# A change to a kernel

A Trainium2 kernel in Tile for eight cores. Each change is traced through the code before it is run; then its result is given, and at the end why.

## The inputs

From the reference program:

~~~python
D_MODEL = 1024
BATCH = 1
SEQ = 1024
DEPTH = 2
A_HEAD_DIM = 64
A_WIDTH = D_MODEL // 2
A_HEADS = A_WIDTH // A_HEAD_DIM
A_DECAY_LORA = 32
A_ICLR_LORA = 32
A_COLS = 4 * A_WIDTH + A_DECAY_LORA + A_ICLR_LORA
A_GN_EPS = 64e-5
B_HEAD_DIM = 64
B_WIDTH = D_MODEL // 2
B_HEADS = B_WIDTH // B_HEAD_DIM
B_KV_HEADS = 2
B_GROUP = B_HEADS // B_KV_HEADS
B_KV_WIDTH = B_KV_HEADS * B_HEAD_DIM
B_COLS = 2 * B_WIDTH + 2 * B_KV_WIDTH
WINDOW = 128
BLOCK = 128
REL_BUCKETS = 32
REL_MAX_DIST = 128
C_KEY_DIM = 128
C_VAL_DIM = 128
C_HEADS = D_MODEL // C_KEY_DIM
C_WIDTH = C_HEADS * C_VAL_DIM
C_COLS = 4 * C_WIDTH
CHUNK = 64
NORM_EPS = 1e-6
NEG_INF = -1e30
kernel_name = 'hybrid_rwkv7_swa_hgrn2_trunk'
_drawn_inputs = setup_float32
def setup_float32(seed: int = 0) -> dict:
    key = jax.random.key(0)
    ks = jax.random.split(key, 23)
    def nrm(k, shape, scale):
        return jax.random.normal(k, shape, jnp.float32) * scale
    def gain(k, n):
        return 1.0 + nrm(k, (n,), 0.05)
    return {
        'x': nrm(ks[0], (BATCH, SEQ, D_MODEL), 1.0),
        'rel_bias_table': nrm(ks[1], (REL_BUCKETS, B_HEADS), 0.5),
        'lower_bounds': nrm(ks[2], (DEPTH, C_HEADS * C_KEY_DIM), 0.1),
        'l0_pre_norm': gain(ks[3], D_MODEL),
        'l0_post_norm': gain(ks[4], D_MODEL),
        'l0_w_in': nrm(ks[5], (D_MODEL, A_COLS + B_COLS), D_MODEL ** -0.5),
        'l0_w_out': nrm(ks[6], (A_WIDTH + B_WIDTH, D_MODEL), (A_WIDTH + B_WIDTH) ** -0.5),
        'a_mu': jax.random.uniform(ks[7], (A_COLS,), jnp.float32),
        'a_w0': jax.random.uniform(ks[8], (A_WIDTH,), jnp.float32, minval=-6.0, maxval=1.0),
        'a_w2': nrm(ks[9], (A_DECAY_LORA, A_WIDTH), 0.1),
        'a_a0': nrm(ks[10], (A_WIDTH,), 0.5),
        'a_a2': nrm(ks[11], (A_ICLR_LORA, A_WIDTH), A_ICLR_LORA ** -0.5),
        'a_k_k': 0.85 + nrm(ks[12], (A_WIDTH,), 0.05),
        'a_k_a': gain(ks[13], A_WIDTH),
        'a_r_k': nrm(ks[14], (A_HEADS, A_HEAD_DIM), 0.1),
        'a_ln_w': gain(ks[15], A_WIDTH),
        'a_ln_b': nrm(ks[16], (A_WIDTH,), 0.01),
        'b_sinks': nrm(ks[17], (B_HEADS,), 1.0),
        'l1_pre_norm': gain(ks[18], D_MODEL),
        'l1_post_norm': gain(ks[19], D_MODEL),
        'l1_w_in': nrm(ks[20], (D_MODEL, C_COLS), D_MODEL ** -0.5),
        'l1_w_out': nrm(ks[21], (C_WIDTH, D_MODEL), C_WIDTH ** -0.5),
        'c_norm_w': gain(ks[22], C_VAL_DIM),
    }
def setup_float32(seed=0):
    import zlib
    import numpy as np
    out = dict(_drawn_inputs(seed))
    spreads = {}
    factors = {'lower_bounds': 7.187, 'a_ln_b': 6.51, 'b_sinks': 8.0}
    for name, (base, spread) in spreads.items():
        noise = np.random.default_rng([zlib.crc32(name.encode()), seed]).standard_normal(out[name].shape)
        drawn = base * np.exp(spread * noise) if base else spread * noise
        out[name] = __import__('jax').numpy.asarray(drawn.astype(out[name].dtype))
    for name, factor in factors.items():
        out[name] = (out[name] * factor).astype(out[name].dtype)
    return out
def setup_inputs():
    return {k: jnp.asarray(v).astype(jnp.bfloat16) for k, v in setup_float32(0).items()}
~~~

## The kernel

This version passes the check below. Parts that the changes do not touch are left out, as marked.

~~~python
import math
import numpy as np
import ml_dtypes
import concourse.bass as bass
import concourse.tile as tile
from concourse import mybir
from concourse.libnrt import PhysicalAddress, get_dma_mask_from_physical, logical_to_physical_core_id
BF = mybir.dt.bfloat16
F32 = mybir.dt.float32
ALU = mybir.AluOpType
AF = mybir.ActivationFunctionType
AX = mybir.AxisListType.X
ET = mybir.EngineType
ALLC = ("core_a", "core_b", "hbm")
GROUPS = [list(range(8))]
LSET = "natural_log_exp_and_others"
SSET = "silu_and_others"
NEG = -1e30
def input_shard_spec():
    v = (ALLC,)
    return {
        "x": (None, ALLC, None),
# ... lines 23 to 35 left out
def _bucket(d):
    big = 16 + (np.log(np.maximum(d, 1).astype(np.float32) / np.float32(16))
                / np.float32(math.log(8.0)) * np.float32(16)).astype(np.int32)
    return np.where(d < 16, d, np.minimum(big, 31))
# ... lines 40 to 75 left out
def kernel(tc, ins, outs):
    nc = tc.nc
    V, S, P, T = nc.vector, nc.scalar, nc.gpsimd, nc.tensor
# ... lines 79 to 82 left out
    e2dram = nc.dram_tensor("e2scratch", [512], BF)
    from contextlib import ExitStack
    with ExitStack() as es:
# ... lines 86 to 91 left out
        def ps(shape, dt=F32):
            _n[0] += 1
            return psp.tile(shape, dt, tag="bank", name=f"ps{_n[0]}")
        def pa(shape, dt=F32):
            _n[0] += 1
            return psa.tile(shape, dt, tag="abank", name=f"pa{_n[0]}")
        cur = [cp]
        def sb(shape, dt=BF, name=None, tag=None):
            _n[0] += 1
            kw = {"tag": tag} if tag else {}
            return cur[0].tile(shape, dt, name=(name or "t") + str(_n[0]), **kw)
        def order(first, then):
            tc.add_manual_dep(then.ins, first.ins.name,
                              mybir.DependencyInfo(mybir.DependencyClass.NoSync, mybir.DependencyReason.DATA),
                              reason="table order")
# ... lines 107 to 112 left out
        def C(k):
            o, n = coff[k]
            return cm[:, o:o + n]
# ... lines 116 to 119 left out
        LORA, GR, GK, GV, GG, GQ, GGB = range(7)
        W0 = sb([128, 8, 7, 64], BF, "W0")
        WKV = sb([128, 8, 256], BF, "WKV")
        rows = sb([16, 2, 64], BF, "rows")
        def dup(ap):
            return ap.unsqueeze(0).unsqueeze(0).to_broadcast([1, 2, 64])
# ... lines 126 to 162 left out
        EPS, GEPS = kc[:, 0:1], kc[:, 1:2]
# ... lines 164 to 170 left out
        T.transpose(out=prA_ps[:], in_=rowsA[0:8, :], identity=ident[0:8, 0:8])
        prA = sb([128, 8], F32, "prA")
        V.tensor_copy(prA[:], prA_ps[:])
        def rms_fin(ss, name):
            r = sb([128, 1], F32, name + "r")
            S.activation(r[:], ss, AF.Ln, scale=1.0 / 1024, bias=EPS)
            e = S.activation(r[:], r[:], AF.Exp, scale=-0.5)
            return r, e
        def norm_T(src, r, pw, name):
            xns = []
            for q in range(2):
                xn = cp.tile([128, 512], BF, name=f"{name}n{q}", tag=f"xn{q}")
                V.tensor_scalar(xn[:], src[:, q * 512:q * 512 + 512], r[:], None, op0=ALU.mult)
                xns.append(xn)
            return [norm_Tq(xns[q], q, pw, name) for q in range(2)]
        def norm_Tq(xn, q, pw, name, split=False):
            tp = ps([128, 4, 128], BF)
            for k in range(4):
                T.transpose(out=tp[:, k, :], in_=xn[:, k * 128:k * 128 + 128], identity=ident)
            h = cp.tile([128, 4, 128], BF, name=f"{name}T{q}", tag=f"hT{q}")
            nd = 2 if split else (4 if q == 0 else 0)
            if nd:
                V.tensor_tensor(h[:, 0:nd], tp[:, 0:nd], pw[:, q * 4:q * 4 + nd].unsqueeze(2).to_broadcast([128, nd, 128]),
                                op=ALU.mult)
            for k in range(nd, 4):
                S.activation(h[:, k], tp[:, k], AF.Copy, scale=pw[:, q * 4 + k:q * 4 + k + 1])
            return h
        def allgather2(src, name):
            dst = [hp.tile([128, 8, 512], BF, name=f"{name}{q}", tag=f"H{q}") for q in range(2)]
            with tc.collective(replica_groups=GROUPS, shared_outs=[d[:] for d in dst], sems=2) as cc:
                incs = [cc.remote_dma_broadcast_einops(dst[q][:], src[q][:].rearrange("p k t -> p (k t)"),
                                                       remote_sem=cc.sems[q], repeat="R p f -> S p R f")
                        for q in range(2)]
                for q in range(2):
                    cc.wait_inc(cc.sems[q], incs[q], acquire=[dst[q][:]])
            v = [d[:].rearrange("p s (k t) -> p s k t", k=4) for d in dst]
            return dst, lambda k, s: v[k // 4][:, s, k % 4, :]
        def alltoall(src, name):
            dst = sb([128, 8, 128], BF, name)
            with tc.collective(replica_groups=GROUPS, shared_outs=[dst[:]], sems=1) as cc:
                (recv,) = cc.sems
                inc = cc.remote_dma_broadcast_einops(dst[:], src.rearrange("p (s f) -> p s f", s=8),
                                                     remote_sem=recv, rearrange="R p S f -> S p R f")
                cc.wait_inc(recv, inc, acquire=[dst[:]])
            return dst
        def warm(src, n):
            p = pa([128, 512])
            for i in range(n):
                T.matmul(p[:], lhsT=ident, rhs=src, start=(i == 0), stop=(i == n - 1))
            return p
        cur[0] = layer0.enter_context(tc.sbuf_pool(name="l0p", bufs=1))
        ngt = sb([128, 128], BF, "ngt")
# ... lines 223 to 226 left out
        P.memset(Hs[:, :, 0:64], 0.0)
        Ms = sb([128, 9, 128], BF, "Ms")
        P.memset(Ms[:, 0, :], 0.0)
        junk = sb([128, 1024], BF, "junk")
        ssx = sb([128, 1], F32, "ssx")
# ... lines 232 to 236 left out
        HS = [slice(0, 64), slice(64, 128)]
# ... lines 238 to 247 left out
        for g in range(2):
            kp0 = ps([128, 128])
            for k in range(8):
                for h in range(2):
                    T.matmul(kp0[HS[h], :], lhsT=WKV[:, k, g * 64:g * 64 + 64], rhs=hT0[k // 4][:, k % 4, :],
                             start=(k == 0), stop=(k == 7))
            V.tensor_copy(kvsend[:, g * 4:g * 4 + 4, 0:128], kp0[:].unsqueeze(1).to_broadcast([128, 4, 128]))
            S.activation(kvsend[:, g * 4:g * 4 + 4, 128:192],
                         vp0[:, g * 64:g * 64 + 64].unsqueeze(1).to_broadcast([128, 4, 64]), AF.Copy, scale=0.5)
        Hd = [hp.tile([128, 8, 512], BF, name=f"H0{q}", tag=f"H{q}") for q in range(2)]
        LG = sb([128, 8, 128], BF, "LG")
        KV = sb([128, 8, 192], BF, "KV")
# ... lines 260 to 271 left out
        T.matmul(e2p[:, 0:384], lhsT=tabc[:], rhs=oh[:], start=True, stop=True)
        S.activation(e2s[:], e2p[:], AF.Copy)
        nc.sync.dma_start(out=e2dram[0:384].unsqueeze(0), in_=e2s[:])
        base = e2dram[0:256]
        nc.sync.dma_start(out=btile[:], in_=bass.AP(tensor=base.tensor, offset=base.offset, ap=[[1, 128], [1, 256]]))
        wps = warm(hT0[0][:].rearrange("p k t -> p (k t)"), 13)
        pr_ps = pa([128, 16], BF)
        T.transpose(out=pr_ps[:, 0:9], in_=rows[0:9].rearrange("r a b -> r (a b)"), identity=ident[0:9, 0:9])
        prm = cp.tile([128, 16], F32, name="prm")
        V.tensor_copy(prm[:, 0:9], pr_ps[:, 0:9])
        def prc(i):
            return prm[:, i:i + 1]
        omu = sb([128, 8], F32, "omu")
        V.tensor_scalar(omu[:, 0:5], prm[:, 0:5], -1.0, 1.0, op0=ALU.mult, op1=ALU.add)
        dmu = sb([128, 2, 128], BF, "dmu")
        V.tensor_scalar(dmu[:, 0], ident, omu[:, 3:4], None, op0=ALU.mult)
        V.tensor_scalar(dmu[:, 1], ident, prm[:, 3:4], None, op0=ALU.mult)
        V.tensor_copy(lw[64:128], lw[0:64])
        hb = sb([128, 8], F32, "hb")
        V.tensor_scalar(hb[:, 0:2], prm[:, 5:7], 0.5, None, op0=ALU.mult)
        V.tensor_scalar(hb[:, 2:3], prc(8), 0.5, None, op0=ALU.mult)
        V.tensor_scalar(hb[:, 3:4], prc(8), -0.5, 1.0, op0=ALU.mult, op1=ALU.add)
        dmv = sb([128, 2, 128], BF, "dmv")
        P.tensor_scalar(dmv[:, 0], ident, omu[:, 2:3], None, op0=ALU.mult)
        P.tensor_scalar(dmv[:, 1], ident, prm[:, 2:3], None, op0=ALU.mult)
        prB = cp.tile([128, 16], F32, name="prB")
# ... lines 298 to 300 left out
        def late_params():
            p = pa([128, 16], BF)
            T.transpose(out=p[:, 0:14], in_=rows1[0:14, :], identity=ident[0:14, 0:14])
            S.activation(prB[:, 0:14], p[:, 0:14], AF.Copy)
            P.tensor_scalar(hb[:, 4:7], prB[:, 11:14], 0.5, None, op0=ALU.mult)
            P.tensor_copy(rkc[:], hb[:, 4:5])
            P.tensor_scalar(cen[:], C("bones"), -1.0 / 64, None, op0=ALU.mult)
            P.tensor_tensor(cen[:], cen[:], ident, op=ALU.add)
        wout0 = cp.tile([128, 8, 1024], BF, name="wout0")
        wp0 = cp.tile([128, 1024], BF, name="wp0")
        W1 = cp.tile([128, 8, 4, 128], BF, name="W1")
        wout1 = cp.tile([128, 8, 1024], BF, name="wout1")
        wp1 = cp.tile([128, 1024], BF, name="wp1")
# ... lines 314 to 326 left out
        def proj_part(p, g, kh):
            for k in (range(kh * 4, kh * 4 + 4) if isinstance(kh, int) else kh):
                for h in range(2):
                    T.matmul(p[HS[h], :], lhsT=W0[:, k, g, :], rhs=Hall[k // 4][:, 4 * h:4 * h + 4, k % 4, :],
                             start=(k == 0), stop=(k == 7))
        MU = {GR: 0, GK: 1, GV: 2, GG: 4}
        def shifted(g, p):
            m = MU[g]
            sf = sb([128, 514], F32, f"sf{g}_", tag=f"sf{g % 2}")
            S.activation(sf[:, 1:513], p[:], AF.Copy, scale=prm[:, m:m + 1])
            V.memset(sf[0:64, 0:1], 0.0)
            V.tensor_copy(sf[64:128, 0:1], sf[0:64, 512:513])
            o = sb([128, 512], BF, f"f{g}_")
            V.scalar_tensor_tensor(o[:], p[:], omu[:, m:m + 1], sf[:, 0:512], op0=ALU.mult, op1=ALU.add)
            return o
        def j8(t):
            return t[:].rearrange("p (j t) -> p j t", j=8)
        def chunk(g, c):
            if c == 0:
                at[g] = pa([128, 512])
            p = at[g]
            for k in (2 * c, 2 * c + 1):
                for h in range(2):
                    T.matmul(p[HS[h], :], lhsT=W0[:, k, g, :], rhs=Hall[k // 4][:, 4 * h:4 * h + 4, k % 4, :],
                             start=(k == 0), stop=(k == 7))
        i64 = C("id64")
        JS = [slice(0, 4), slice(4, 8)]
        GH = [slice(0, 256), slice(256, 512)]
        def tr64(src3):
            tp = ps([128, 8, 64], BF)
            for j in range(8):
                for h in range(2):
                    T.transpose(out=tp[HS[h], j, :], in_=src3[HS[h], j, :], identity=ident[HS[h], HS[h]])
            return tp
        def lev(k):
            return C("lev")[:, k * 64:k * 64 + 64].unsqueeze(1).to_broadcast([128, 4, 64])
        def ev(q, dst, src):
            if q == 0:
                V.tensor_copy(dst, src)
            else:
                S.activation(dst, src, AF.Copy)
        tanhs = []
        YT = sb([128, 1024], BF, "YT")
        at = {}
        qs = sb([128, 512], BF, "qs")
        thb = sb([128, 512], BF, "thb")
        sgb = sb([128, 512], BF, "sgb")
        thg = sb([128, 512], BF, "thg")
        sga = sb([128, 512], BF, "sga")
        pmat = sb([128, 8, 256], BF, "pmat")
        mx = sb([128, 8], F32, "mx")
        nm = sb([128, 8], F32, "nm")
        sm = sb([128, 8], F32, "sm")
        esk = sb([128, 8], F32, "esk")
        rd = sb([128, 8], F32, "rd")
        ptT = sb([128, 8, 2, 128], BF, "ptT")
        rounds = [(0, 0), (0, 1), (2, 0), (2, 1)]
        def a_score(r, u):
            i0, h = rounds[r]
            b0 = h * 4 + i0
            if u == 0:
                at["sp", r] = pa([128, 2, 256])
            sp = at["sp", r]
            i = i0 + u
            T.matmul(sp[:, u, :], lhsT=C("anti"), rhs=btile[:], start=True, stop=False)
            if b0 + u == 0:
                T.matmul(sp[:, u, 0:128], lhsT=C("anti"), rhs=ngt[:], start=False, stop=False)
                T.matmul(sp[:, u, 128:256], lhsT=qs[HS[h], i * 128:i * 128 + 128], rhs=KV[HS[h], 0, 0:128],
                         start=False, stop=True)
            else:
                T.matmul(sp[:, u, :], lhsT=qs[HS[h], i * 128:i * 128 + 128],
                         rhs=KV[HS[h], b0 + u - 1:b0 + u + 1, 0:128], start=False, stop=True)
        def a_bs(r):
            i0, h = rounds[r]
            b0 = h * 4 + i0
            return i0, h, b0, slice(b0, b0 + 2)
        def a_max(r):
            i0, h, b0, bs = a_bs(r)
            V.reduce_max(mx[:, bs], at["sp", r][:], axis=AX)
            V.tensor_scalar(nm[:, bs], mx[:, bs], -1.0, nsk[:], op0=ALU.mult, op1=ALU.min)
        def a_exp(r, u):
            i0, h, b0, bs = a_bs(r)
            S.activation(pmat[:, b0 + u, :], at["sp", r][:, u, :], AF.Exp, bias=nm[:, b0 + u:b0 + u + 1],
                         accum_out=sm[:, b0 + u:b0 + u + 1])
            if u == 0:
                S.activation(esk[:, bs], nm[:, bs], AF.Exp, bias=sink[:])
        def a_den(r):
            i0, h, b0, bs = a_bs(r)
            V.tensor_tensor(sm[:, bs], sm[:, bs], esk[:, bs], op=ALU.add)
            V.reciprocal(rd[:, bs], sm[:, bs])
            P.tensor_tensor(pmat[:, bs], pmat[:, bs], rd[:, bs].unsqueeze(2).to_broadcast([128, 2, 256]), op=ALU.mult)
        def a_tr(r):
            i0, h, b0, bs = a_bs(r)
            tp = at["tp", r] = pa([128, 4, 128], BF)
            for u in range(2):
                for a in range(2):
                    T.transpose(out=tp[:, 2 * u + a, :], in_=pmat[:, b0 + u, a * 128:a * 128 + 128], identity=ident)
        def a_trev(r):
            i0, h, b0, bs = a_bs(r)
            S.activation(ptT[:, bs].rearrange("p b a t -> p (b a) t"), at["tp", r][:], AF.Copy)
        def a_pv(r):
            i0, h, b0, bs = a_bs(r)
            ov = at["ov", r] = pa([128, 256])
            for u in range(2):
                b = b0 + u
                for a in range(2):
                    if b == 0 and a == 0:
                        continue
                    T.matmul(ov[HS[h], u * 128:u * 128 + 128], lhsT=KV[:, b - 1 + a, 128:192],
                             rhs=ptT[:, b, a], start=(a == 0 or b == 0), stop=(a == 1))
        def a_out(r):
            i0, h, b0, bs = a_bs(r)
            V.tensor_tensor(YT[64:128, b0 * 128:b0 * 128 + 256], at["ov", r][HS[h], :],
                            sgb[HS[h], i0 * 128:i0 * 128 + 256], op=ALU.mult)
        def f_gq2():
            S.activation(qs[:], at[GQ][:], AF.Copy, scale=0.125)
        gb16 = sb([128, 512], BF, "gb16")
        ga1 = sb([128, 512], BF, "ga1")
        gash = sb([128, 514], BF, "gash")
        fg = sb([128, 512], BF, "fg")
        def silu2(dst, th, x):
            P.tensor_tensor(dst[:], th[:], x[:], op=ALU.mult)
            P.tensor_tensor(dst[:], dst[:], x[:], op=ALU.add)
        def f_gb2():
            tanhs.append(S.activation(thb[:], at[GGB][:], AF.Tanh, scale=0.5))
            S.activation(gb16[:], at[GGB][:], AF.Copy)
        def f_gb3():
            silu2(sgb, thb, gb16)
        def f_ga2():
            S.activation(gash[:, 1:513], at[GG][:], AF.Copy, scale=prm[:, 4:5])
            S.activation(ga1[:], at[GG][:], AF.Copy, scale=omu[:, 4:5])
            P.memset(gash[0:64, 0:1], 0.0)
            P.tensor_copy(gash[64:128, 0:1], gash[0:64, 512:513])
            P.tensor_tensor(fg[:], ga1[:], gash[:, 0:512], op=ALU.add)
        def f_ga3():
            tanhs.append(S.activation(thg[:], fg[:], AF.Tanh, scale=0.5))
            pre = S.preload_act_table_set(LSET)
            for t in tanhs:
                order(t, pre)
        def f_ga4():
            silu2(sga, thg, fg)
        pK = ps([128, 512])
        flp = ps([128, 512])
        pR_ = ps([128, 512])
        zw = ps([128, 512])
# ... lines 472 to 475 left out
        for h in range(2):
            T.matmul(flp[HS[h], :], lhsT=dmu[HS[h], 0, HS[h]], rhs=LGf[HS[h], h * 512:h * 512 + 512], start=True, stop=False)
            if h == 0:
                T.matmul(flp[HS[h], 1:512], lhsT=dmu[HS[h], 1, HS[h]], rhs=LGf[HS[h], 0:511], start=False, stop=True)
            else:
                T.matmul(flp[HS[h], :], lhsT=dmu[HS[h], 1, HS[h]], rhs=LGf[HS[h], 511:1023], start=False, stop=True)
        lt = sb([128, 512], BF, "lt")
        tanhs.append(S.activation(lt[:], flp[:], AF.Tanh))
# ... lines 484 to 489 left out
        thw = sb([128, 512], F32, "thw")
        tanhs.append(S.activation(thw[:], zw[:], AF.Tanh, scale=0.5, bias=hb[:, 0:1]))
        for h in range(2):
            T.matmul(za[HS[h], :], lhsT=lw[HS[h], 1, :], rhs=fl[HS[h], :], start=True, stop=True)
# ... lines 494 to 510 left out
        def e_of(q, first):
            c3 = cum[:, GH[q]].rearrange("p (j t) -> p j t", j=4)
            if first:
                S.activation(E1[:, JS[q], 2:66], c3, AF.Exp)
            else:
                S.activation(E2[:, JS[q]], c3, AF.Exp, scale=-1.0)
        for q in range(2):
            V.tensor_scalar(lgw[:, GH[q]], thw[:, GH[q]], cE, cE, op0=ALU.mult, op1=ALU.add)
        for q in range(2):
            V.tensor_tensor_scan(cum[:, GH[q]], smask[:, GH[q]], lgw[:, GH[q]], 0.0, op0=ALU.mult, op1=ALU.add)
        fk = shifted(GK, pK)
        e_of(0, True)
        V.tensor_scalar(kk[:], fk[:], prc(7), None, op0=ALU.mult)
        fr = shifted(GR, pR_)
        e_of(1, True)
        S.activation(sq[:], fk[:], AF.Square, scale=prc(7))
        ssp = ps([128, 8])
        for j in range(8):
# ... lines 529 to 531 left out
        proj_part(pV, GV, 1)
        tanhs.append(S.activation(tha[:], za[:], AF.Tanh, scale=0.5, bias=hb[:, 1:2]))
        e_of(0, False)
        e_of(1, False)
        for c in range(2):
            chunk(GQ, c)
        S.activation(vraw[:, 1:513], pV[:], AF.Copy)
        AR = sb([128, 2, 8, 64], BF, "AR")
        bt = sb([128, 8, 64], BF, "bt")
# ... lines 541 to 543 left out
        SB_ = sb([128, 8, 2, 64], BF, "SB")
        SK_ = sb([128, 8, 2, 64], BF, "SK")
        LT = [sb([128, 8, 64], BF, "LT") for _ in range(6)]
        vt = sb([128, 8, 64], BF, "vt")
        RHS = sb([128, 8, 128], BF, "RHS")
# ... lines 549 to 553 left out
        def score(lh, q):
            p = ps([128, 4, 2, 64])
            for jj in range(4):
                j = q * 4 + jj
                for h in range(2):
                    T.matmul(p[HS[h], jj], lhsT=lh[HS[h], j, :], rhs=AR[HS[h], :, j, :], start=True, stop=True)
            return p
        Tm = [sb([128, 4, 64], BF, f"Tm{q}") for q in range(2)]
        TT = [sb([128, 4, 64], BF, f"TT{q}") for q in range(2)]
        psb = []
        V.tensor_tensor(AR[:, 0, JS[0]], j8(kk)[:, JS[0]], E1[:, JS[0], 1:65], op=ALU.mult)
        V.tensor_scalar(r2[:], ssp[:], 1e-24, None, op0=ALU.max)
        V.reciprocal(r2[:], r2[:])
        for q in range(2):
            if q:
                V.tensor_tensor(AR[:, 0, JS[q]], j8(kk)[:, JS[q]], E1[:, JS[q], 1:65], op=ALU.mult)
            V.tensor_tensor(AR[:, 1, JS[q]], j8(fr)[:, JS[q]], E1[:, JS[q], 2:66], op=ALU.mult)
        for q in range(2):
            P.tensor_tensor(mr[:, JS[q]], m2.unsqueeze(1).to_broadcast([128, 4, 2, 64]),
                            r2[:, JS[q]].unsqueeze(2).unsqueeze(3).to_broadcast([128, 4, 2, 64]), op=ALU.mult)
        V.tensor_scalar(bb[:], tha[:], 0.5, 0.5, op0=ALU.mult, op1=ALU.add)
        V.tensor_tensor(bb[:], kk[:], bb[:], op=ALU.mult)
        for q in range(2):
            V.tensor_tensor(bt[:, JS[q]], j8(bb)[:, JS[q]], E2[:, JS[q]], op=ALU.mult)
            psb.append(score(bt, q))
        for c in range(2, 4):
            chunk(GQ, c)
        f_gq2()
        for c in range(2):
            chunk(GGB, c)
        V.tensor_scalar(km[:], tha[:], hb[:, 2:3], hb[:, 3:4], op0=ALU.mult, op1=ALU.add)
        V.tensor_copy(vraw[64:128, 0:1], vraw[0:64, 512:513])
        for q in range(2):
            js = JS[q]
            V.tensor_tensor(SB_[:, js], psb[q][:], mr[:, js], op=ALU.mult)
            NT = SB_[:, js, 0, :]
            V.tensor_tensor(LT[0][:, js], NT, lev(0), op=ALU.mult)
            V.tensor_tensor(TT[q][:], LT[0][:, js], i64.unsqueeze(1).to_broadcast([128, 4, 64]), op=ALU.add)
            P.tensor_tensor(LT[1][:, js], NT, lev(1), op=ALU.mult)
        eCb = E1[:, :, 65:66].to_broadcast([128, 8, 64])
        for k in range(2, 4):
            for q in range(2):
                P.tensor_tensor(LT[k][:, JS[q]], SB_[:, JS[q], 0, :], lev(k), op=ALU.mult)
        P.tensor_tensor(bh[:], bt[:], eCb, op=ALU.mult)
        for k in range(4, 6):
            for q in range(2):
                P.tensor_tensor(LT[k][:, JS[q]], SB_[:, JS[q], 0, :], lev(k), op=ALU.mult)
        P.tensor_tensor(dD[:], i64.unsqueeze(1).to_broadcast([128, 8, 64]), eCb, op=ALU.mult)
        def ev_ident(dst, src):
            V.tensor_tensor(dst, src, i64.unsqueeze(1).to_broadcast([128, 4, 64]), op=ALU.add)
        def plain(lhs, rhs, off=0):
            p = ps([128, 4, 64])
            for j in range(4):
                for h in range(2):
                    T.matmul(p[HS[h], j, :], lhsT=lhs[HS[h], off + j, :], rhs=rhs[HS[h], j, :], start=True, stop=True)
            return p
        def w1(q):
            p = ps([128, 4, 64])
            for jj in range(4):
                j = q * 4 + jj
                for h in range(2):
                    T.matmul(p[HS[h], jj, :], lhsT=vraw[HS[h], j * 64 + 1:j * 64 + 65], rhs=dmv[HS[h], 0, HS[h]],
                             start=True, stop=False)
                    T.matmul(p[HS[h], jj, :], lhsT=vraw[HS[h], j * 64:j * 64 + 64], rhs=dmv[HS[h], 1, HS[h]],
                             start=False, stop=True)
            S.activation(vt[:, JS[q]], p[:], AF.Copy)
        def w2():
            S.activation(RHS[:, :, 0:64], tr64(AR[:, 0])[:], AF.Copy, scale=-1.0)
        def w3a():
            V.tensor_tensor(km[:], km[:], fk[:], op=ALU.mult)
        def w3b():
            V.tensor_tensor(kt2[:], j8(km), E2[:], op=ALU.mult)
            P.tensor_tensor(kh[:], kt2[:], eCb, op=ALU.mult)
            P.tensor_tensor(rkm[:], fr[:], km[:], op=ALU.mult)
        def w4(q):
            at["sk", q] = score(kt2, q)
        def w4e(q, u):
            V.tensor_tensor(SK_[:, q * 4 + 2 * u:q * 4 + 2 * u + 2], at["sk", q][:, 2 * u:2 * u + 2],
                            m2.unsqueeze(1).to_broadcast([128, 2, 2, 64]), op=ALU.mult)
        def w5():
            p = ps([128, 8, 64])
            for j in range(8):
                for h in range(2):
                    T.matmul(p[HS[h], j, :], lhsT=SK_[HS[h], j, 0, :], rhs=vt[HS[h], j, :], start=True, stop=True)
            S.activation(RHS[:, :, 64:128], p[:], AF.Copy)
        def w6():
            at["bht"] = tr64(bh[:])
        def w6e(q):
            V.tensor_tensor(bht[:, JS[q]], at["bht"][:, JS[q]], r2[:, JS[q]].unsqueeze(2).to_broadcast([128, 4, 64]),
                            op=ALU.mult)
        def w7():
            S.activation(kht[:], tr64(kh[:])[:], AF.Copy)
        def ch(g, c):
            return lambda: chunk(g, c)
        def A(f, *a):
            return lambda: f(*a)
        slot = {
            1: ([A(w1, 0), w3a], [A(w1, 1), w3b, A(chunk, GG, 0)]),
            2: ([A(w4, 0), f_gb2], [A(w4, 1), A(w4e, 0, 0), A(w4e, 0, 1), A(chunk, GG, 1)]),
            3: ([A(w4e, 1, 0), A(chunk, GG, 2)], [A(w4e, 1, 1), A(a_score, 0, 0)]),
            4: ([w2, w5], [A(a_score, 0, 1), A(chunk, GG, 3)]),
            5: ([w6, A(w6e, 0)], [w7, A(w6e, 1), f_ga2]),
        }
# ... lines 657 to 664 left out
        for k in range(1, 6):
            X = [sb([128, 4, 64], BF, f"X{q}") for q in range(2)]
# ... lines 667 to 679 left out
        WU = sb([128, 8, 128], BF, "WU")
        GT = sb([128, 8, 64], BF, "GT")
        RT = sb([128, 8, 64], BF, "RT")
        V.tensor_copy(Ms[64:128, 0, 0:64], i64[64:128, :])
        for q in range(2):
            p = ps([128, 4, 128])
# ... lines 686 to 691 left out
            if q == 0:
                a_max(0)
        def gh(q, eg, eh):
            pG = ps([128, 4, 64])
            pH = ps([128, 4, 64])
            T.matmul(pG[:], lhsT=ident, rhs=dD[:, JS[q]], start=True, stop=True)
            for jj in range(4):
                j = q * 4 + jj
                for h in range(2):
                    T.matmul(pG[HS[h], jj, :], lhsT=WU[HS[h], j, 0:64], rhs=bht[HS[h], j, :], start=False, stop=True,
                             skip_group_check=True)
            for jj in range(4):
                j = q * 4 + jj
                for h in range(2):
                    T.matmul(pH[HS[h], jj, :], lhsT=kht[HS[h], j, :], rhs=vt[HS[h], j, :], start=True, stop=False)
                    T.matmul(pH[HS[h], jj, :], lhsT=bht[HS[h], j, :], rhs=WU[HS[h], j, 64:128], start=False, stop=True)
            ev(eg, GT[:, JS[q]], pG[:])
            ev(eh, Hs[:, JS[q], 64:128], pH[:])
        gh(0, 0, 1)
        def rt():
            pR = ps([128, 8, 64])
            T.matmul(pR[:], lhsT=ident, rhs=AR[:, 1], start=True, stop=True)
            for j in range(8):
                for h in range(2):
                    T.matmul(pR[HS[h], j, :], lhsT=WU[HS[h], j, 0:64], rhs=SB_[HS[h], j, 1, :], start=False, stop=True,
                             skip_group_check=True)
            S.activation(RT[:], pR[:], AF.Copy)
        yp = ps([128, 8, 64])
        prp = ps([64, 8, 64])
        def y_init():
            T.matmul(yp[:], lhsT=zer[:], rhs=AR[:, 1], start=True, stop=True)
        def y_of(j):
            for h in range(2):
                T.matmul(yp[HS[h], j, :], lhsT=WU[HS[h], j, 64:128], rhs=SB_[HS[h], j, 1, :], start=False, stop=True,
                         skip_group_check=True)
                T.matmul(yp[HS[h], j, :], lhsT=vt[HS[h], j, :], rhs=SK_[HS[h], j, 1, :], start=False, stop=True,
                         skip_group_check=True)
                T.matmul(yp[HS[h], j, :], lhsT=Ms[HS[h], j, 64:128], rhs=RT[HS[h], j, :], start=False, stop=True,
                         skip_group_check=True)
            T.matmul(prp[:, j, :], lhsT=Ms[64:128, j, 0:64], rhs=RT[64:128, j, :], start=True, stop=True)
        dS = sb([128, 8, 64], BF, "dS")
        sbn = sb([128, 8], F32, "sbn")
        def f_bonus():
            p = ps([128, 8])
            for j in range(8):
                for h in range(2):
                    T.matmul(p[HS[h], j:j + 1], lhsT=rkm[HS[h], j * 64:j * 64 + 64], rhs=rkc[HS[h], :], start=True, stop=True)
            S.activation(sbn[:], p[:], AF.Copy)
            P.tensor_tensor(dS[:], i64.unsqueeze(1).to_broadcast([128, 8, 64]),
                            sbn[:].unsqueeze(2).to_broadcast([128, 8, 64]), op=ALU.mult)
        def f_bonus2():
            bp = at["bp"] = ps([128, 8, 64])
            for j in range(8):
                for h in range(2):
                    T.matmul(bp[HS[h], j, :], lhsT=vt[HS[h], j, :], rhs=dS[HS[h], j, :], start=True, stop=True)
        step_fill = [
            [A(gh, 1, 1, 1), y_init],
            [rt, A(a_exp, 0, 0), A(a_exp, 0, 1)],
            [A(a_score, 1, 0), f_ga3],
            [A(a_den, 0), A(a_score, 1, 1), f_gb3, A(y_of, 0)],
            [A(a_max, 1), A(y_of, 1), A(y_of, 2), f_ga4],
            [A(a_tr, 0), A(a_trev, 0), A(a_exp, 1, 0), A(a_exp, 1, 1), A(y_of, 3)],
            [A(a_pv, 0), A(a_den, 1), A(y_of, 4), A(y_of, 5), f_bonus],
            [A(a_score, 2, 0), A(y_of, 6)],
        ]
        for j in range(8):
            pm = ps([128, 128])
            for h in range(2):
                T.matmul(pm[HS[h], :], lhsT=GT[HS[h], j, :], rhs=Ms[HS[h], j, :], start=True, stop=True)
            V.tensor_tensor(Ms[:, j + 1, :], pm[:], Hs[:, j, :], op=ALU.add)
            for w in step_fill[j]:
                w()
        y_of(7)
        rph = sb([64, 512], BF, "rph")
        S.activation(rph[:], prp[:].rearrange("p j t -> p (j t)"), AF.Copy)
        yb16 = sb([128, 512], BF, "yb16")
        ypf = yp[:].rearrange("p j t -> p (j t)")
        T.matmul(ypf[64:128, :], lhsT=Ms[0:64, 8, 64:128], rhs=rph[:], start=False, stop=True, skip_group_check=True)
        a_score(2, 1)
        a_out(0)
        a_max(2)
        a_tr(1)
        ysq = sb([128, 512], BF, "ysq")
        gr = sb([128, 512], F32, "gr")
        yn = sb([128, 512], BF, "yn")
        for q in range(2):
            ev(q, yb16[:, GH[q]], ypf[:, GH[q]])
        ycs, vps = [], []
        for q in range(2):
            yc = ps([128, 256])
            T.matmul(yc[:], lhsT=cen[:], rhs=yb16[:, GH[q]], start=True, stop=True)
            ycs.append(yc)
        for q in range(2):
            S.activation(ysq[:, GH[q]], ycs[q][:], AF.Square)
            vp = ps([128, 256])
            T.matmul(vp[:], lhsT=C("bones"), rhs=ysq[:, GH[q]], start=True, stop=True)
            vps.append(vp)
        f_bonus2()
        for u in range(2):
            a_score(3, u)
        a_trev(1)
        a_pv(1)
        a_max(3)
        for q in range(2):
            S.activation(gr[:, GH[q]], vps[q][:], AF.Ln, scale=1.0 / 64, bias=GEPS)
            S.activation(gr[:, GH[q]], gr[:, GH[q]], AF.Exp, scale=-0.5)
        for u in range(2):
            a_exp(2, u)
        a_den(2)
        a_tr(2)
        a_out(1)
        for u in range(2):
            a_exp(3, u)
        a_den(3)
        a_trev(2)
        a_pv(2)
        a_tr(3)
        a_trev(3)
        a_pv(3)
        bpf = at["bp"][:].rearrange("p j t -> p (j t)")
        for q in range(2):
            V.scalar_tensor_tensor(yn[:, GH[q]], ycs[q][:], hb[:, 5:6], gr[:, GH[q]], op0=ALU.mult, op1=ALU.mult)
            V.scalar_tensor_tensor(yn[:, GH[q]], bpf[:, GH[q]], hb[:, 6:7], yn[:, GH[q]], op0=ALU.add, op1=ALU.add)
            for h in range(2):
                V.tensor_tensor(YT[0:64, h * 512 + q * 256:h * 512 + q * 256 + 256], yn[HS[h], GH[q]],
                                sga[HS[h], GH[q]], op=ALU.mult)
        a_out(2)
        a_out(3)
        def out_proj(YT, wout, wp, xres, name, odt, nwarm, sx=None, pool=None):
            YR = alltoall(YT[:], name + "yr")
            warm(YT[:, 0:512], nwarm)
            pp = [ps([128, 256]) for _ in range(4)]
            QC = [slice(c * 256, c * 256 + 256) for c in range(4)]
            for c in range(4):
                for r in range(8):
                    T.matmul(pp[c][:], lhsT=YR[:, r, :], rhs=wout[:, r, QC[c]], start=(r == 0), stop=(r == 7))
            junk = sb([128, 256], BF, name + "jk")
            junk2 = sb([128, 256], BF, name + "jk2")
            ss = sb([128, 3, 4], F32, name + "ss")
            sA = sb([128, 8], F32, name + "sA")
            tmp = sb([128, 1024], F32, name + "tm")
            for c in range(4):
                S.activation(junk[:], pp[c][:], AF.Square, accum_out=ss[:, 0, c:c + 1])
                V.tensor_tensor(tmp[:, QC[c]], pp[c][:], wp[:, QC[c]], op=ALU.mult)
                if sx is not None:
                    S.activation(junk[:], tmp[:, QC[c]], AF.Square, accum_out=ss[:, 1, c:c + 1])
                if c == 3:
                    V.tensor_reduce(out=sA[:, 0:1], in_=ss[:, 0:1, :], axis=AX, op=ALU.add)
                if sx is not None:
                    V.scalar_tensor_tensor(junk2[:], tmp[:, QC[c]], 2.0, xres[:, QC[c]], op0=ALU.mult, op1=ALU.mult,
                                           accum_out=ss[:, 2, c:c + 1])
            r1, re = rms_fin(sA[:, 0:1], name)
            xo = (pool or cur[0]).tile([128, 1024], odt, name=name + "xo")
            hT = []
            if sx is not None:
                V.tensor_reduce(out=sA[:, 1:3], in_=ss[:, 1:3, :], axis=AX, op=ALU.add)
                V.scalar_tensor_tensor(sA[:, 3:4], sA[:, 1:2], r1[:], sA[:, 2:3], op0=ALU.mult, op1=ALU.add)
                V.scalar_tensor_tensor(sA[:, 4:5], sA[:, 3:4], r1[:], sx, op0=ALU.mult, op1=ALU.add)
                r2_, re = rms_fin(sA[:, 4:5], name + "n")
                for q in range(2):
                    cs = slice(q * 512, q * 512 + 512)
                    V.scalar_tensor_tensor(xo[:, cs], tmp[:, cs], r1[:], xres[:, cs], op0=ALU.mult, op1=ALU.add)
                    xn = cp.tile([128, 512], BF, name=f"{name}xn{q}", tag=f"xn{q}")
                    V.tensor_scalar(xn[:], xo[:, cs], r2_[:], None, op0=ALU.mult)
                    hT.append(norm_Tq(xn, q, prB, name + "h", split=True))
            else:
                for c in range(4):
                    V.scalar_tensor_tensor(xo[:, QC[c]], tmp[:, QC[c]], r1[:], xres[:, QC[c]], op0=ALU.mult, op1=ALU.add)
            return xo, hT, re
        x1, hT1, r1e = out_proj(YT, wout0, wp0, xs, "o0", BF, 6, sx=ssx[:], pool=cp)
        layer0.close()
# ... lines 863 to 872 left out
        V.tensor_tensor(lbt[:, 0:1], prB[:, 10:11], prB[:, 9:10], op=ALU.subtract)
        tanh1.append(S.activation(lbt[:, 0:1], lbt[:, 0:1], AF.Tanh, scale=0.5))
        order(pre, tanh1[0])
        V.tensor_scalar(lbt[:, 1:2], lbt[:, 0:1], -0.25, 0.25, op0=ALU.mult, op1=ALU.add)
        V.tensor_scalar(lbt[:, 2:3], lbt[:, 0:1], 0.25, 0.75, op0=ALU.mult, op1=ALU.add)
        V.tensor_scalar(lbt[:, 3:4], lbt[:, 1:2], -1.0, None, op0=ALU.mult)
        def part1(p, g, q, kh):
            for k in range(kh * 4, kh * 4 + 4):
                T.matmul(p[:], lhsT=W1[:, k, g, :], rhs=H1[kh][:, 4 * q:4 * q + 4, k % 4, :], start=(k == 0), stop=(k == 7))
        CS = [slice(0, 512), slice(512, 1024)]
        BS = [slice(0, 4), slice(4, 8)]
# ... lines 884 to 906 left out
        for q in range(2):
            tanh1.append(S.activation(th[:, CS[q]], pf_[q][:], AF.Tanh, scale=0.5))
        for dst, o in ((sq1, 2), (sg1, 4)):
            for q in range(2):
# ... lines 911 to 925 left out
        TINY = kc[:, 2:3]
        def fl2(t, q):
            return t[:, BS[q]].rearrange("p a b -> p (a b)")
        for q in range(2):
            V.tensor_scalar(fg[:, CS[q]], th[:, CS[q]], lbt[:, 1:2], lbt[:, 2:3], op0=ALU.mult, op1=ALU.add)
            st = slice(q * 8, q * 8 + 8)
            fs = fg[:].rearrange("p (a b) -> p a b", b=64)[:, st, 0:1]
            V.tensor_copy(dz[:].rearrange("p (a b) -> p a b", b=64)[:, st, 0:1], fs)
            V.memset(fs, 0.0)
            V.tensor_tensor_scan(cpd[:, CS[q]], fg[:, CS[q]], dz[:, CS[q]], 0.0, op0=ALU.mult, op1=ALU.add)
            P.tensor_scalar(kf[:, CS[q]], th[:, CS[q]], lbt[:, 3:4], lbt[:, 1:2], op0=ALU.mult, op1=ALU.add)
        for q in range(2):
            V.tensor_tensor(qd[:, BS[q], 64:128], s4[:, BS[q], 1, :], c4[:, BS[q], 1, :], op=ALU.mult)
# ... lines 939 to 942 left out
        for q in range(2):
            bs = BS[q]
            V.tensor_copy(gt0[:, bs], g4[:, bs, 0, 63:64])
            V.tensor_tensor(g4[:, bs, 0, :], g4[:, bs, 0, :], gt0[:, bs].to_broadcast([128, 4, 64]), op=ALU.subtract)
            S.activation(en[:, CS[q]], g64[:, CS[q]], AF.Exp, scale=-1.0)
        for q in range(2):
            V.tensor_tensor(fl2(ki, q), kf[:, CS[q]], en[:, CS[q]], op=ALU.mult)
        for q in range(2):
            ev(1, vi[:, BS[q]], ips[q][:])
            tp = ps([128, 4, 128], BF)
            for bq in range(4):
                T.transpose(out=tp[:, bq, :], in_=ki[:, q * 4 + bq, :], identity=ident)
            ev(0, kit[:, BS[q]], tp[:])
        kvp = []
        for q in range(2):
# ... lines 958 to 961 left out
            kvp.append(p)
            S.activation(ep[:, BS[q]], g4[:, BS[q], 0, :], AF.Exp)
        SC = sb([128, 8, 128], BF, "SC")
        U = sb([128, 8, 128], F32, "U")
        Zb = sb([128, 8, 128], BF, "Zb")
        tri4 = C("tri").unsqueeze(1).to_broadcast([128, 4, 128])
        def kvb(b):
            return kvp[b // 4][:, b % 4, :]
        scp = []
        def scores(q):
            p = ps([128, 4, 128])
            for bq in range(4):
                b = q * 4 + bq
                T.matmul(p[0:64, bq, :], lhsT=ki[:, b, 0:64], rhs=qd[:, b, :], start=True, stop=True)
                T.matmul(p[64:128, bq, 64:128], lhsT=ki[:, b, 64:128], rhs=qd[:, b, 64:128], start=True, stop=True)
                T.matmul(p[64:128, bq, 0:64], lhsT=zer[:, 0:64], rhs=qd[:, b, 0:64], start=True, stop=True)
            scp.append(p)
        def qd1(q):
            V.tensor_tensor(qd[:, BS[q], 0:64], s4[:, BS[q], 0, :], ep[:, BS[q]], op=ALU.mult)
        def scm(q):
            V.tensor_tensor(SC[:, BS[q]], scp[q][:], tri4, op=ALU.mult)
        def ustep(b):
            prev = U[:, b]
            if b < 6:
                V.scalar_tensor_tensor(U[:, b + 1], prev, fb[:, b:b + 1], kvb(b + 1), op0=ALU.mult, op1=ALU.add)
            if b % 2 == 0:
                S.activation(Zb[:, b + 1], prev, AF.Copy, scale=fb[:, b:b + 1])
            else:
                P.tensor_scalar(Zb[:, b + 1], prev, fb[:, b:b + 1], None, op0=ALU.mult)
        S.activation(U[:, 0], kvb(0), AF.Copy)
        ustep(0)
        qd1(0)
# ... lines 994 to 1009 left out
        def o_a(c):
            p = ps([128, 2, 128])
            for u in range(2):
                b = c * 2 + u
                T.matmul(p[:, u, :], lhsT=vi[:, b, :], rhs=SC[:, b, :], start=True, stop=(b == 0))
                if b:
                    T.matmul(p[:, u, :], lhsT=Zb[:, b, :], rhs=qd[:, b, :], start=False, stop=True)
            cs = slice(c * 256, c * 256 + 256)
            pf = p[:].rearrange("p a b -> p (a b)")
            S.activation(o16[:, cs], pf, AF.Square)
            V.scalar_tensor_tensor(og[:, cs], pf, prB[:, 8:9], sg1[:, cs], op0=ALU.mult, op1=ALU.mult)
        def o_b(c):
            cs = slice(c * 256, c * 256 + 256)
            p2 = pa([128, 256])
            T.matmul(p2[:], lhsT=C("ones"), rhs=o16[:, cs], start=True, stop=True)
            S.activation(rs[:, cs], p2[:], AF.Ln, scale=1.0 / 128, bias=EPS)
            S.activation(rsb[:, cs], rs[:, cs], AF.Exp, scale=-0.5)
            V.tensor_tensor(YT1[:, cs], og[:, cs], rsb[:, cs], op=ALU.mult)
# ... lines 1028 to 1036 left out
        QC = [slice(c * 256, c * 256 + 256) for c in range(4)]
# ... lines 1038 to 1058 left out
~~~

## The check

Each version is built for the chip and then run in the instruction-level simulator with its race detector on. The run must end, and the outputs must be finite and agree with the reference within bounds. A version can fail by a data race, a semaphore race, a deadlock, NaN or inf, wrong values, a read of memory that it has not written, or a refusal by the build. The simulator fills memory that was never written with NaN and refuses most reads of bytes that still belong to an earlier tile. Tile gives a tile its slot at its first write; tiles of one tag take their slots in the order in which the code first writes them, while other ready work may be reordered; a deadlock over slots is found when the kernel is built.

## Change 1, to the kernel above

~~~diff
--- before.py
+++ after.py
@@ -414,15 +414,19 @@
             i0, h, b0, bs = a_bs(r)
             V.tensor_tensor(sm[:, bs], sm[:, bs], esk[:, bs], op=ALU.add)
             V.reciprocal(rd[:, bs], sm[:, bs])
-            P.tensor_tensor(pmat[:, bs], pmat[:, bs], rd[:, bs].unsqueeze(2).to_broadcast([128, 2, 256]), op=ALU.mult)
+            for u in range(2):
+                V.tensor_scalar(pmat[:, b0 + u], pmat[:, b0 + u], rd[:, b0 + u:b0 + u + 1], None, op0=ALU.mult)
         def a_tr(r):
             i0, h, b0, bs = a_bs(r)
             tp = at["tp", r] = pa([128, 4, 128], BF)
             for u in range(2):
                 for a in range(2):
                     T.transpose(out=tp[:, 2 * u + a, :], in_=pmat[:, b0 + u, a * 128:a * 128 + 128], identity=ident)
-        def a_trev(r):
+        def a_trev(r, e=1):
             i0, h, b0, bs = a_bs(r)
+            if e == 0:
+                V.tensor_copy(ptT[:, bs].rearrange("p b a t -> p (b a) t"), at["tp", r][:])
+                return
             S.activation(ptT[:, bs].rearrange("p b a t -> p (b a) t"), at["tp", r][:], AF.Copy)
         def a_pv(r):
             i0, h, b0, bs = a_bs(r)
@@ -744,15 +748,18 @@
             for j in range(8):
                 for h in range(2):
                     T.matmul(bp[HS[h], j, :], lhsT=vt[HS[h], j, :], rhs=dS[HS[h], j, :], start=True, stop=True)
+        rph = sb([64, 512], BF, "rph")
+        def f_rph(q):
+            S.activation(rph[:, GH[q]], prp[:, JS[q]].rearrange("p j t -> p (j t)"), AF.Copy)
         step_fill = [
-            [A(gh, 1, 1, 1), y_init],
-            [rt, A(a_exp, 0, 0), A(a_exp, 0, 1)],
-            [A(a_score, 1, 0), f_ga3],
-            [A(a_den, 0), A(a_score, 1, 1), f_gb3, A(y_of, 0)],
-            [A(a_max, 1), A(y_of, 1), A(y_of, 2), f_ga4],
-            [A(a_tr, 0), A(a_trev, 0), A(a_exp, 1, 0), A(a_exp, 1, 1), A(y_of, 3)],
-            [A(a_pv, 0), A(a_den, 1), A(y_of, 4), A(y_of, 5), f_bonus],
-            [A(a_score, 2, 0), A(y_of, 6)],
+            [A(gh, 1, 1, 1), y_init, f_ga3, A(a_score, 1, 0)],
+            [rt, f_bonus, A(a_exp, 0, 0), A(a_exp, 0, 1)],
+            [A(a_score, 1, 1), f_gb3, A(a_max, 1), A(y_of, 0)],
+            [A(a_den, 0), A(y_of, 1), f_ga4, A(a_score, 2, 0)],
+            [A(a_exp, 1, 0), A(a_exp, 1, 1), A(a_score, 2, 1), A(y_of, 2)],
+            [A(a_max, 2), A(a_tr, 0), A(y_of, 3)],
+            [A(a_trev, 0), A(f_rph, 0), A(a_den, 1), A(y_of, 4), A(y_of, 5)],
+            [A(a_exp, 2, 0), A(a_exp, 2, 1), A(a_pv, 0), A(y_of, 6), A(y_of, 7), A(f_rph, 1)],
         ]
         for j in range(8):
             pm = ps([128, 128])
@@ -761,60 +768,59 @@
             V.tensor_tensor(Ms[:, j + 1, :], pm[:], Hs[:, j, :], op=ALU.add)
             for w in step_fill[j]:
                 w()
-        y_of(7)
-        rph = sb([64, 512], BF, "rph")
-        S.activation(rph[:], prp[:].rearrange("p j t -> p (j t)"), AF.Copy)
         yb16 = sb([128, 512], BF, "yb16")
         ypf = yp[:].rearrange("p j t -> p (j t)")
-        T.matmul(ypf[64:128, :], lhsT=Ms[0:64, 8, 64:128], rhs=rph[:], start=False, stop=True, skip_group_check=True)
-        a_score(2, 1)
-        a_out(0)
-        a_max(2)
-        a_tr(1)
+        for q in range(2):
+            T.matmul(ypf[64:128, GH[q]], lhsT=Ms[0:64, 8, 64:128], rhs=rph[:, GH[q]], start=False, stop=True,
+                     skip_group_check=True)
         ysq = sb([128, 512], BF, "ysq")
         gr = sb([128, 512], F32, "gr")
+        grb = sb([128, 512], BF, "grb")
         yn = sb([128, 512], BF, "yn")
+        yb = sb([128, 512], BF, "yb")
         for q in range(2):
             ev(q, yb16[:, GH[q]], ypf[:, GH[q]])
+        a_tr(1)
         ycs, vps = [], []
         for q in range(2):
             yc = ps([128, 256])
             T.matmul(yc[:], lhsT=cen[:], rhs=yb16[:, GH[q]], start=True, stop=True)
             ycs.append(yc)
+        for u in range(2):
+            a_score(3, u)
+        a_den(2)
         for q in range(2):
             S.activation(ysq[:, GH[q]], ycs[q][:], AF.Square)
             vp = ps([128, 256])
             T.matmul(vp[:], lhsT=C("bones"), rhs=ysq[:, GH[q]], start=True, stop=True)
             vps.append(vp)
+        a_max(3)
+        a_trev(1, 0)
+        a_tr(2)
+        a_pv(1)
         f_bonus2()
-        for u in range(2):
-            a_score(3, u)
-        a_trev(1)
-        a_pv(1)
-        a_max(3)
         for q in range(2):
             S.activation(gr[:, GH[q]], vps[q][:], AF.Ln, scale=1.0 / 64, bias=GEPS)
-            S.activation(gr[:, GH[q]], gr[:, GH[q]], AF.Exp, scale=-0.5)
-        for u in range(2):
-            a_exp(2, u)
-        a_den(2)
-        a_tr(2)
-        a_out(1)
+            S.activation(grb[:, GH[q]], gr[:, GH[q]], AF.Exp, scale=-0.5)
+        for q in range(2):
+            V.scalar_tensor_tensor(yn[:, GH[q]], ycs[q][:], hb[:, 5:6], sga[:, GH[q]], op0=ALU.mult, op1=ALU.mult)
         for u in range(2):
             a_exp(3, u)
+        a_trev(2, 0)
+        a_pv(2)
+        a_out(0)
+        a_out(1)
         a_den(3)
-        a_trev(2)
-        a_pv(2)
         a_tr(3)
         a_trev(3)
         a_pv(3)
         bpf = at["bp"][:].rearrange("p j t -> p (j t)")
         for q in range(2):
-            V.scalar_tensor_tensor(yn[:, GH[q]], ycs[q][:], hb[:, 5:6], gr[:, GH[q]], op0=ALU.mult, op1=ALU.mult)
-            V.scalar_tensor_tensor(yn[:, GH[q]], bpf[:, GH[q]], hb[:, 6:7], yn[:, GH[q]], op0=ALU.add, op1=ALU.add)
+            V.scalar_tensor_tensor(yb[:, GH[q]], bpf[:, GH[q]], hb[:, 6:7], sga[:, GH[q]], op0=ALU.add, op1=ALU.mult)
+            V.tensor_tensor(yn[:, GH[q]], yn[:, GH[q]], grb[:, GH[q]], op=ALU.mult)
             for h in range(2):
                 V.tensor_tensor(YT[0:64, h * 512 + q * 256:h * 512 + q * 256 + 256], yn[HS[h], GH[q]],
-                                sga[HS[h], GH[q]], op=ALU.mult)
+                                yb[HS[h], GH[q]], op=ALU.add)
         a_out(2)
         a_out(3)
         def out_proj(YT, wout, wp, xres, name, odt, nwarm, sx=None, pool=None):
~~~

### Trace

1. Hunks in order:
- `a_den`: one GpSimd multiply over `pmat[:, bs]` becomes two VectorE `tensor_scalar` in place on `pmat[:, b0 + u]`.
- `a_trev`: gains `e`; with 0, VectorE copies the `abank` tile into `ptT`.
- `rph` is created earlier; `f_rph(q)` evacuates half of `prp`.
- `step_fill`: reordered. `f_ga3`, `f_bonus`, the scores and `a_exp(2, *)` move forward; `a_trev(0)` and `a_pv(0)` shift; `y_of(7)` comes inside.
- Tail: the `ypf[64:128]` matmul splits by `GH[q]`; new `grb` and `yb`; the order of attention rounds 1 to 3 changes; the final arithmetic is refactored.

2. `a_den`. `pmat[:, b0 + u]` is [128, 256] BF, and `rd[:, b0 + u:b0 + u + 1]` is [128, 1] F32, a per-partition scalar. For r=1, b0=4, so u=0,1 cover blocks 4 and 5, the same as `bs`. Input and output coincide exactly, so the split-port hazard for partly overlapping operands does not arise. `rd` comes from the preceding `V.reciprocal`, and Tile adds the semaphore for that same-engine read. The values equal the old broadcast multiply.

3. `a_trev(r, 0)`. The source is `pa([128, 4, 128], BF)` in PSUM, read by VectorE. The Trainium skill's PSUM page allows VectorE reads of any dtype at element alignment. The destination is [128, 4, 128] in SBUF, so shapes match.

4. Is every attention read after its write?
- Round 0: `a_max(0)` runs in the WU loop, `a_exp(0, *)` in step 1, `a_den(0)` in 3, `a_tr(0)` in 5, `a_trev(0)` in 6, `a_pv(0)` in 7, `a_out(0)` in the tail.
- Round 1: scores in steps 0 and 2, `a_max(1)` later in step 2, exps in 4, `a_den(1)` in 6, then `a_tr(1)`, `a_trev(1, 0)`, `a_pv(1)`, `a_out(1)`.
- Round 2: scores in 3 and 4, `a_max(2)` in 5, exps in 7, `a_den(2)`, `a_tr(2)`, `a_trev(2, 0)`, `a_pv(2)`, `a_out(2)`.
- Round 3: scores, `a_max(3)`, exps, `a_den(3)`, transpose, evacuation, product, output, all in the tail.
No call is lost or doubled. `sgb`, which `a_out` reads, comes from `f_gb3` in step 2.

5. Does the recurrence still feed `y_of`? Step j writes `Ms[:, j + 1, :]`. `y_of(0)` in step 2 uses Ms 0 and `RT` from step 1. A middle trip: `y_of(4)` and `y_of(5)` in step 6 need Ms 4 and 5, written in steps 3 and 4. Last: `y_of(7)` in step 7 needs Ms 7, written in step 6. `y_init` in step 0 precedes all of them, and the tail's Ms 8 is written by step 7's add. `GT` and `Hs` for j=4..7 come from `gh(1, 1, 1)` in step 0.

6. `f_rph(0)` in step 6 reads `prp[:, JS[0]]`, j=0..3; the last of these is written by `y_of(3)` in step 5. `f_rph(1)` follows `y_of(7)` inside step 7. Could ScalarE read that bank while `y_of(4)` writes it? They touch one tile, and Tile serialises two engines on one bank within a tensor, so `y_of(4)`'s `prp` matmul waits. Its `start=True` clears bits but not data, and each `prp` product is a single matmul, so columns 0..255 survive.

7. Split final matmul. `JS[q]` of `prp` flattens to 256 columns, matching `GH[q]` of `rph` and `ypf`. With `start=False`, the columns must have their bits set. `y_init` wrote all 512 columns on 128 partitions of that bank with `start=True`, and no later `start=True` targets `yp`. Both halves therefore accumulate as the single matmul did, ahead of the `ev` reads.

8. `f_bonus` at step 1 reads `rkm` (from `w3b` in `slot`) and `rkc`, written in `late_params`. Could that call come later than step 1? The call itself is in a left-out line, but no omission lies between `step_fill` and the tail's use of `cen`, which the same function writes. The call therefore precedes the loop. `dS` is still there for `f_bonus2`.

9. `f_ga3` in step 0 reads `fg` from `f_ga2` in slot 5. All other appends to `tanhs` visible are earlier, so each `order(t, pre)` edge points from an earlier instruction and makes no cycle. `f_ga4` in step 3 follows `thg`.

10. Slots, `abank`. The first-write order becomes sp0, sp1, sp2, tp0, ov0, tp1, sp3, tp2, ov1, ov2, tp3, ov3. A deadlock needs a release that depends on a later tile of the tag. sp r is freed by `a_max` and `a_exp(r)`, which need only sp r; tp r by `a_trev(r)`; ov r by `a_out(r)`, which needs `sgb`. `a_out(0)` stands in the code after ov2 is written: does that block? By its data it depends on ov0 and `sgb` alone, so likely not. The pool's `bufs` is left out, but no data edge runs backwards.

11. Slots, `bank`. Order: pm0, pG, pH, yp, pm1, pR, the bonus tile, pm2, prp, then the pm tiles, then yc0, yc1, vp0, vp1, bp. The bonus tile is freed by the `sbn` copy; prp by `f_rph(1)`; yp by the two `ev` calls before yc0. yc is now freed by the `ysq` squares and the new `yn` product, which needs only `hb` and `sga`; vp by Ln. None needs bp, while bp is freed by `yb` before `pp`.

12. Arithmetic. The old result was (yc·w·gr + bp + b)·sga. The new one is (yc·w·sga)·grb + (bp + b)·sga, the same in algebra. `grb` and the products round to bf16, adding a few roundings of relative size near 2^-9; no new cancellation appears. `grb` is written by Exp from `gr` after Ln; `yb` and `yn` are written before the add.

13. Operands. Each `scalar_tensor_tensor` has one PSUM tensor (`ycs[q]` or `bpf`) and one SBUF tensor. The final add takes `yn[HS[h]]` and `yb[HS[h]]`, which start in the same quadrant. No GpSimd operation touches PSUM. `grb` and `yb` add 2 KiB per partition; the pool total cannot be formed from the printed lines.

14. Weighing: no traced access lacks its writer. The riskiest new access is the half read of `prp` during further `y_of` writes, closed by Tile's bank tracking and by single-matmul groups that leave other columns' data alone. What remains are the left-out `bufs` counts and the extra bf16 rounding, both minor. The forecast is a pass.

Verdict before the run: it passes the check (chance of passing: 88 in 100).

### Result

The version failed with a data race.

~~~text
concourse.bass_interp.WorkerRaceCondition: Worker process crashed during simulation: 1 (exit code 1), 3 (exit code 1), 4 (exit code 1), 5 (exit code 1), 6 (exit code 1), 7 (exit code 1), 8 (exit code 1)
Worker 1 raised bass_rust.PsumBankConflict: PSUM bank conflict (core 0): PE WRITE(ps193_1155) and the earlier PE WRITE(ps193_1155) both use PSUM bank 4, partitions 64-95, and nothing orders them: the earlier instruction is PE instruction #1520 and engine PE is only synchronized with PE instructions through #1488. PSUM collision: two Tensor Engine matmuls from different row tiles (stationary operands at SBUF partitions 64 and 0, tiling mode 64x64) write the same PSUM bank quadrant (partitions 64-127 and 64-127) without ordering. The PE array runs different row tiles of one tiling mode concurren [cut]
Prior Instruction I-1362 :  PE Matmult out=[dt.float32@ps193_1155_set+33216:[[512, 64], [1, 64]]] in=[dt.bfloat16@RT188_1100_set+33216:[[512, 64], [1, 64]], dt.bfloat16@Ms20_176_set+74688:[[1152, 64], [1, 64]]] start_tensor_calc=False stop_tensor_calc=True tile_size=(64, 64) tile_position=(64, 64) ldweights=False  layer=timed_kernel
Current Instruction I-1366 :  PE Matmult out=[dt.float32@ps193_1155_set+32768:[[512, 64], [1, 256]]] in=[dt.bfloat16@rph197_1159_set:[[512, 64], [1, 256]], dt.bfloat16@Ms20_176_set+1088:[[1152, 64], [1, 64]]] start_tensor_calc=False stop_tensor_calc=True tile_size=(64, 64) tile_position=(0, 64) ldweights=False  update:S[PE_88]++1 layer=timed_kernel
Prior Instruction Traceback:
File "kernel.py", line 770, in kernel
w()
File "kernel.py", line 653, in <lambda>
return lambda: f(*a)
File "kernel.py", line 733, in y_of
T.matmul(yp[HS[h], j, :], lhsT=Ms[HS[h], j, 64:128], rhs=RT[HS[h], j, :], start=False, stop=True,
~~~

## Trying a fix

The message names two TensorE writes to `ps193_1155`, bank 4, with no order. The prior one, I-1362, writes at +33216, 448 columns past +32768, which is j=7; its `Ms` offset 74688 is row 64, block 7, column 64. It is the `Ms` product of `y_of(7)` for h=1, row tile 64. The current one, I-1366, has row tile 0 and 256 columns from `rph` offset 0: the q=0 half of the tail matmul. Before the change it read all of `rph`, whose copy waited for the `prp` product that ends `y_of(7)`. The split by `GH[q]` lets q=0 wait only for `f_rph(0)`, which needs j=0..3. Queue order does not separate different row tiles of one tiling mode. The repair can restore that wait: one matmul over all of `rph` reads `f_rph(1)`'s half too. Swapping the halves would rest on queue order only to keep q=0 behind the wait of q=1.

~~~diff
--- before.py
+++ after.py
@@ -771,7 +771,5 @@
         yb16 = sb([128, 512], BF, "yb16")
         ypf = yp[:].rearrange("p j t -> p (j t)")
-        for q in range(2):
-            T.matmul(ypf[64:128, GH[q]], lhsT=Ms[0:64, 8, 64:128], rhs=rph[:, GH[q]], start=False, stop=True,
-                     skip_group_check=True)
+        T.matmul(ypf[64:128, :], lhsT=Ms[0:64, 8, 64:128], rhs=rph[:], start=False, stop=True, skip_group_check=True)
         ysq = sb([128, 512], BF, "ysq")
         gr = sb([128, 512], F32, "gr")
~~~

The single matmul reads both halves of `rph`, so it waits for `f_rph(1)`, which follows the last product of `y_of(7)` and therefore its earlier `yp` writes. Columns, values and space are unchanged, and both `ev` copies still follow. The split evacuation stays. The remaining risk is a second fault in the reordered tail, which the first run may not have reached, or the added bf16 roundings; both look small. Chance of passing: 88 in 100.

The patched version passed the check.

The pass confirms that one matmul over all of `rph` supplies the missing wait; the patched version was not run on a chip. It cures the fault: a real dependency on `f_rph(1)` now covers `y_of(7)`. It gives up the split of the final matmul and the chance for its first half to run before `f_rph(1)`; the split evacuation stays. No other place needed mending for this check.

## Why change 1 failed

The rule comes from the Trainium skill's PSUM page: TensorE writes from different row tiles of one tiling mode into one bank and quadrant need ordering, and program order on PE does not give it. Disjoint columns do not help. Before the change, the ScalarE copy of all of `prp` was the protection.

A chip would be harmed if the two overlap: the page measured error 1004 at four or more fp32 columns per matmul, and these have 64 and 256.

The trace in hindsight. Step 7 went wrong. It tested bits and column counts, then wrote "Both halves therefore accumulate as the single matmul did, ahead of the `ev` reads". It assumed that PE order suffices and never compared the row tiles of the writers of `yp`: partitions 64 to 127 for `y_of` h=1, 0 to 63 for `lhsT=Ms[0:64, 8, 64:128]`.

It also did not ask what still covered `y_of(7)` once the copy was halved. The `pm` matmul behind `Ms` 8 comes before `y_of(7)`, so that operand brings no such wait. The q=1 half still waits for `f_rph(1)`, after `y_of(7)`.

Step 6 saw the half read but followed only the ScalarE against PE order. Step 14's "closed by Tile's bank tracking" is right for that ScalarE read of `prp`, but the step was wrong to take that read as the riskiest access and to leave only `bufs` and rounding open: the tracking orders two engines, not the two PE row tiles that write `yp`. The trace named no second fault, and the patched version showed none.

To carry over. When a change moves or splits a matmul, or an evacuation or other work that a matmul waits for, list the stationary start partitions of every matmul writing the same PSUM bank and quadrant. For each pair from different row tiles of one tiling mode, find the wait that still covers the earlier one.
